# Retention and attention schedule in the mixer: PSUM bank assignment, waits and engine order around the last two input projections

A Trainium2 kernel in raw Bass, reviewed for correctness before it was run.

## The reference

~~~python
import math
import jax, jax.numpy as jnp
from jax import lax
import numpy as np
D_MODEL = 1024
BATCH = 1
SEQ = 256
DEPTH = 2
CHUNK = 64
Q_BLOCK = 128
EPS = 1e-6
DA_HEADS = 4
DA_HEAD_DIM = 32
DA_V_DIM = 2 * DA_HEAD_DIM
DA_WIDTH = DA_HEADS * DA_V_DIM
DA_QK = DA_HEADS * 2 * DA_HEAD_DIM
SSM_HEADS = 8
SSM_HEAD_DIM = 64
SSM_WIDTH = SSM_HEADS * SSM_HEAD_DIM
SSM_STATE = 64
SSM_GROUPS = 2
SSM_CONV = 4
SSM_CONV_CH = SSM_WIDTH + 2 * SSM_GROUPS * SSM_STATE
RET_HEADS = 4
RET_KEY_DIM = 64
RET_V_DIM = 64
RET_WIDTH = RET_HEADS * RET_V_DIM
RET_QK = RET_HEADS * RET_KEY_DIM
ROPE_BASE = 10000.0
MIX_WIDTH = DA_WIDTH + SSM_WIDTH + RET_WIDTH
IN_SIZES = (DA_QK, DA_QK, DA_WIDTH,
            SSM_WIDTH, SSM_CONV_CH, SSM_HEADS,
            RET_QK, RET_QK, RET_WIDTH, RET_WIDTH)
IN_TOTAL = sum(IN_SIZES)
REL_BUCKETS = 32
REL_MAX_DIST = 128
FFN_DENSE = 2752
N_EXPERTS = 8
TOP_K = 2
FFN_EXPERT = 3584
N_DENSE_LAYERS = (DEPTH + 1) // 2
N_MOE_LAYERS = DEPTH // 2
kernel_name = "hybrid_diffattn_ssd_retention_moe"
def _split_points():
    pts, acc = [], 0
    for n in IN_SIZES[:-1]:
        acc += n
        pts.append(acc)
    return pts
def rmsnorm(x, g):
    xf = x.astype(jnp.float32)
    y = xf * lax.rsqrt(jnp.mean(xf * xf, axis=-1, keepdims=True) + EPS)
    return (y * g.astype(jnp.float32)).astype(x.dtype)
def t5_bucket(rel):
    half = REL_BUCKETS // 2
    max_exact = half // 2
    ret = jnp.where(rel > 0, half, 0)
    n = jnp.abs(rel)
    nf = jnp.maximum(n, 1).astype(jnp.float32)
    large = max_exact + (jnp.log(nf / max_exact) / math.log(REL_MAX_DIST / max_exact)
                         * (half - max_exact)).astype(jnp.int32)
    large = jnp.minimum(large, half - 1)
    return ret + jnp.where(n < max_exact, n, large)
def rotary(u):
    s, dh = u.shape[1], u.shape[-1]
    inv = 1.0 / (ROPE_BASE ** (jnp.arange(0, dh, 2, dtype=jnp.float32) / dh))
    ang = jnp.arange(s, dtype=jnp.float32)[:, None] * inv[None, :]
    cos = jnp.cos(ang)[None, :, None, :]
    sin = jnp.sin(ang)[None, :, None, :]
    u1, u2 = u[..., : dh // 2], u[..., dh // 2:]
    return jnp.concatenate([u1 * cos - u2 * sin, u1 * sin + u2 * cos], axis=-1).astype(u.dtype)
def diff_attention(q, k, v, lam, lam_init, rel_table, head_gain):
    b, s = q.shape[:2]
    nblk = s // Q_BLOCK
    scale = DA_HEAD_DIM ** -0.5
    k_pos = jnp.arange(s)
    qb = q.reshape(b, nblk, Q_BLOCK, DA_HEADS, 2, DA_HEAD_DIM).transpose(1, 0, 2, 3, 4, 5)
    def block(args):
        q_blk, i = args
        q_pos = i * Q_BLOCK + jnp.arange(Q_BLOCK)
        bias = rel_table[t5_bucket(k_pos[None, :] - q_pos[:, None])]
        bias = bias.astype(jnp.float32).transpose(2, 0, 1)
        allowed = (k_pos[None, :] // CHUNK) <= (q_pos[:, None] // CHUNK)
        logits = jnp.einsum('bqhtd,bkhtd->bhtqk', q_blk, k).astype(jnp.float32) * scale
        logits = jnp.where(allowed, logits + bias[None, :, None], -jnp.inf)
        p = jax.nn.softmax(logits, axis=-1)
        attn = p[:, :, 0] - lam * p[:, :, 1]
        return jnp.einsum('bhqk,bkhe->bqhe', attn.astype(v.dtype), v)
    out = lax.map(block, (qb, jnp.arange(nblk)))
    out = out.transpose(1, 0, 2, 3, 4).reshape(b, s, DA_HEADS, DA_V_DIM)
    out = rmsnorm(out, head_gain) * (1.0 - lam_init)
    return out.reshape(b, s, DA_WIDTH)
def causal_dwconv(u, w, bias):
    c = u.shape[-1]
    y = lax.conv_general_dilated(u, w[:, None, :].astype(u.dtype), window_strides=(1,),
                                 padding=[(SSM_CONV - 1, 0)],
                                 dimension_numbers=('NWC', 'WIO', 'NWC'),
                                 feature_group_count=c)
    return y + bias
def ssd_mixer(z, xbc_raw, dt_raw, conv_w, conv_b, dt_bias, a_log, d_skip, norm_g):
    b, s, _ = z.shape
    nc = s // CHUNK
    rep = SSM_HEADS // SSM_GROUPS
    xbc = jax.nn.silu(causal_dwconv(xbc_raw, conv_w, conv_b))
    xs, bm, cm = jnp.split(xbc, [SSM_WIDTH, SSM_WIDTH + SSM_GROUPS * SSM_STATE], axis=-1)
    xs = xs.reshape(b, nc, CHUNK, SSM_HEADS, SSM_HEAD_DIM)
    bm = jnp.repeat(bm.reshape(b, nc, CHUNK, SSM_GROUPS, SSM_STATE), rep, axis=3)
    cm = jnp.repeat(cm.reshape(b, nc, CHUNK, SSM_GROUPS, SSM_STATE), rep, axis=3)
    dt = jax.nn.softplus(dt_raw.astype(jnp.float32) + dt_bias)
    a = (-jnp.exp(a_log) * dt).reshape(b, nc, CHUNK, SSM_HEADS).transpose(0, 3, 1, 2)
    a_cs = jnp.cumsum(a, axis=-1)
    xdt = xs * dt.reshape(b, nc, CHUNK, SSM_HEADS)[..., None]
    causal = jnp.tril(jnp.ones((CHUNK, CHUNK), dtype=bool))
    seg = a_cs[..., :, None] - a_cs[..., None, :]
    lmat = jnp.exp(jnp.where(causal, seg, -jnp.inf))
    cb = jnp.einsum('bclhn,bcshn->bhcls', cm, bm) * lmat
    y_diag = jnp.einsum('bhcls,bcshp->bclhp', cb, xdt)
    decay_states = jnp.exp(a_cs[..., -1:] - a_cs)
    states = jnp.einsum('bclhn,bhcl,bclhp->bchpn', bm, decay_states, xdt)
    chunk_decay = jnp.exp(a_cs[..., -1])
    def step(h, inp):
        st, dec = inp
        return h * dec[..., None, None] + st, h
    h0 = jnp.zeros((b, SSM_HEADS, SSM_HEAD_DIM, SSM_STATE), states.dtype)
    _, prev = lax.scan(step, h0, (states.transpose(1, 0, 2, 3, 4), chunk_decay.transpose(2, 0, 1)))
    prev = prev.transpose(1, 0, 2, 3, 4)
    y_off = jnp.einsum('bclhn,bchpn,bhcl->bclhp', cm, prev, jnp.exp(a_cs))
    y = (y_diag + y_off + xs * d_skip[:, None]).reshape(b, s, SSM_WIDTH)
    y = (y * jax.nn.silu(z)).reshape(b, s, SSM_GROUPS, SSM_WIDTH // SSM_GROUPS)
    y = rmsnorm(y, norm_g.reshape(SSM_GROUPS, SSM_WIDTH // SSM_GROUPS))
    return y.reshape(b, s, SSM_WIDTH)
def retention(q, k, v, g, head_gain):
    b, s, _ = q.shape
    nc = s // CHUNK
    q = rotary(q.reshape(b, s, RET_HEADS, RET_KEY_DIM))
    k = rotary(k.reshape(b, s, RET_HEADS, RET_KEY_DIM)) * (RET_KEY_DIM ** -0.5)
    v = v.reshape(b, nc, CHUNK, RET_HEADS, RET_V_DIM)
    q = q.reshape(b, nc, CHUNK, RET_HEADS, RET_KEY_DIM)
    k = k.reshape(b, nc, CHUNK, RET_HEADS, RET_KEY_DIM)
    log_gamma = jnp.log1p(-jnp.power(2.0, -5.0 - jnp.arange(RET_HEADS, dtype=jnp.float32)))
    idx = jnp.arange(CHUNK, dtype=jnp.float32)
    intra_decay = jnp.exp(log_gamma[:, None, None] * jnp.abs(idx[:, None] - idx[None, :]))
    scores = jnp.einsum('bclhd,bcshd->bhcls', q, k) * intra_decay[:, None]
    o_intra = jnp.einsum('bhcls,bcshe->bclhe', scores, v)
    key_decay = jnp.exp(log_gamma[:, None] * (CHUNK - 1 - idx)[None, :])
    kv = jnp.einsum('bcshd,hs,bcshe->bchde', k, key_decay, v)
    chunk_decay = jnp.exp(log_gamma * CHUNK)
    def step(state, kv_c):
        return state * chunk_decay[:, None, None] + kv_c, state
    s0 = jnp.zeros((b, RET_HEADS, RET_KEY_DIM, RET_V_DIM), kv.dtype)
    _, prev = lax.scan(step, s0, kv.transpose(1, 0, 2, 3, 4))
    prev = prev.transpose(1, 0, 2, 3, 4)
    query_decay = jnp.exp(log_gamma[:, None] * (idx + 1.0)[None, :])
    o_cross = jnp.einsum('bclhd,bchde,hl->bclhe', q, prev, query_decay)
    o = (o_intra + o_cross).reshape(b, s, RET_HEADS, RET_V_DIM)
    o = rmsnorm(o, head_gain).reshape(b, s, RET_WIDTH)
    return jax.nn.silu(g) * o
def swiglu(h, w_gate, w_up, w_down):
    return (jax.nn.silu(h @ w_gate) * (h @ w_up)) @ w_down
def moe_swiglu(h, router_w, e_gate, e_up, e_down):
    b, s, d = h.shape
    t = h.reshape(b * s, d)
    logits = (t @ router_w).astype(jnp.float32)
    top_val, top_idx = lax.top_k(logits, TOP_K)
    gates = jax.nn.softmax(top_val, axis=-1)
    combine = jnp.sum(jax.nn.one_hot(top_idx, N_EXPERTS, dtype=jnp.float32) * gates[..., None], axis=1)
    out = jnp.zeros_like(t)
    for e in range(N_EXPERTS):
        y = swiglu(t, e_gate[e], e_up[e], e_down[e])
        out = out + combine[:, e:e + 1].astype(t.dtype) * y
    return out.reshape(b, s, d)
def setup_inputs(seed: int = 0) -> dict:
    key = jax.random.key(seed)
    ks = jax.random.split(key, 32)
    f32 = jnp.float32
    nrm = lambda k, shape, sc: jax.random.normal(k, shape, f32) * sc
    gain = lambda k, shape: 1.0 + 0.02 * jax.random.normal(k, shape, f32)
    dt0 = jnp.exp(jax.random.uniform(ks[13], (DEPTH, SSM_HEADS), f32, math.log(1e-3), math.log(1e-1)))
    return {
        "x": nrm(ks[0], (BATCH, SEQ, D_MODEL), 1.0),
        "w_in": nrm(ks[1], (DEPTH, D_MODEL, IN_TOTAL), D_MODEL ** -0.5),
        "w_out": nrm(ks[2], (DEPTH, MIX_WIDTH, D_MODEL), MIX_WIDTH ** -0.5),
        "attn_norm": gain(ks[3], (DEPTH, D_MODEL)),
        "ffn_norm": gain(ks[4], (DEPTH, D_MODEL)),
        "final_norm": gain(ks[5], (D_MODEL,)),
        "rel_bias": nrm(ks[6], (REL_BUCKETS, DA_HEADS), 0.3),
        "lambda_q1": nrm(ks[7], (DEPTH, DA_HEAD_DIM), 0.1),
        "lambda_k1": nrm(ks[8], (DEPTH, DA_HEAD_DIM), 0.1),
        "lambda_q2": nrm(ks[9], (DEPTH, DA_HEAD_DIM), 0.1),
        "lambda_k2": nrm(ks[10], (DEPTH, DA_HEAD_DIM), 0.1),
        "da_head_norm": gain(ks[11], (DEPTH, DA_V_DIM)),
        "conv_w": nrm(ks[12], (DEPTH, SSM_CONV, SSM_CONV_CH), SSM_CONV ** -0.5),
        "conv_b": nrm(ks[14], (DEPTH, SSM_CONV_CH), 0.02),
        "dt_bias": dt0 + jnp.log(-jnp.expm1(-dt0)),
        "a_log": jnp.log(jax.random.uniform(ks[15], (DEPTH, SSM_HEADS), f32, 1.0, 16.0)),
        "d_skip": 1.0 + 0.1 * jax.random.normal(ks[16], (DEPTH, SSM_HEADS), f32),
        "ssm_norm": gain(ks[17], (DEPTH, SSM_WIDTH)),
        "ret_head_norm": gain(ks[18], (DEPTH, RET_V_DIM)),
        "w_gate": nrm(ks[19], (N_DENSE_LAYERS, D_MODEL, FFN_DENSE), D_MODEL ** -0.5),
        "w_up": nrm(ks[20], (N_DENSE_LAYERS, D_MODEL, FFN_DENSE), D_MODEL ** -0.5),
        "w_down": nrm(ks[21], (N_DENSE_LAYERS, FFN_DENSE, D_MODEL), FFN_DENSE ** -0.5),
        "router_w": nrm(ks[22], (N_MOE_LAYERS, D_MODEL, N_EXPERTS), D_MODEL ** -0.5),
        "e_gate": nrm(ks[23], (N_MOE_LAYERS, N_EXPERTS, D_MODEL, FFN_EXPERT), D_MODEL ** -0.5),
        "e_up": nrm(ks[24], (N_MOE_LAYERS, N_EXPERTS, D_MODEL, FFN_EXPERT), D_MODEL ** -0.5),
        "e_down": nrm(ks[25], (N_MOE_LAYERS, N_EXPERTS, FFN_EXPERT, D_MODEL), FFN_EXPERT ** -0.5),
    }
def reference(x, w_in, w_out, attn_norm, ffn_norm, final_norm, rel_bias,
              lambda_q1, lambda_k1, lambda_q2, lambda_k2, da_head_norm,
              conv_w, conv_b, dt_bias, a_log, d_skip, ssm_norm, ret_head_norm,
              w_gate, w_up, w_down, router_w, e_gate, e_up, e_down):
    b, s, _ = x.shape
    split_pts = _split_points()
    for layer in range(DEPTH):
        h = rmsnorm(x, attn_norm[layer])
        proj = h @ w_in[layer]
        (da_q, da_k, da_v, ssm_z, ssm_xbc, ssm_dt,
         ret_q, ret_k, ret_v, ret_g) = jnp.split(proj, split_pts, axis=-1)
        lam_init = 0.8 - 0.6 * math.exp(-0.3 * layer)
        lam = (jnp.exp(jnp.sum(lambda_q1[layer] * lambda_k1[layer]).astype(jnp.float32))
               - jnp.exp(jnp.sum(lambda_q2[layer] * lambda_k2[layer]).astype(jnp.float32)) + lam_init)
        out_a = diff_attention(da_q.reshape(b, s, DA_HEADS, 2, DA_HEAD_DIM),
                               da_k.reshape(b, s, DA_HEADS, 2, DA_HEAD_DIM),
                               da_v.reshape(b, s, DA_HEADS, DA_V_DIM),
                               lam, lam_init, rel_bias, da_head_norm[layer])
        out_b = ssd_mixer(ssm_z, ssm_xbc, ssm_dt, conv_w[layer], conv_b[layer], dt_bias[layer],
                          a_log[layer], d_skip[layer], ssm_norm[layer])
        out_c = retention(ret_q, ret_k, ret_v, ret_g, ret_head_norm[layer])
        mix = jnp.concatenate([out_a.astype(x.dtype), out_b.astype(x.dtype), out_c.astype(x.dtype)], axis=-1)
        x = x + mix @ w_out[layer]
        h = rmsnorm(x, ffn_norm[layer])
        if layer % 2 == 0:
            i = layer // 2
            x = x + swiglu(h, w_gate[i], w_up[i], w_down[i])
        else:
            i = layer // 2
            x = x + moe_swiglu(h, router_w[i], e_gate[i], e_up[i], e_down[i])
    return rmsnorm(x, final_norm)
_drawn_inputs = setup_inputs
def setup_inputs(seed=0):
    import zlib
    import numpy as np
    out = dict(_drawn_inputs(seed))
    spreads = {}
    factors = {'final_norm': 7.312,
     'lambda_k2': 12.552,
     'ret_head_norm': 4.657,
     'ffn_norm': 3.086,
     'lambda_q1': 3.01,
     'lambda_k1': 3.033,
     'da_head_norm': 7.601,
     'conv_b': 2.722,
     'ssm_norm': 3.908}
    for name, (base, spread) in spreads.items():
        noise = np.random.default_rng([zlib.crc32(name.encode()), seed]).standard_normal(out[name].shape)
        drawn = base * np.exp(spread * noise) if base else spread * noise
        out[name] = __import__('jax').numpy.asarray(drawn.astype(out[name].dtype))
    for name, factor in factors.items():
        out[name] = (out[name] * factor).astype(out[name].dtype)
    return out
~~~

## The kernel before

This version passed the check below.

Parts that the change does not touch are left out, as marked.

~~~python
import math
from contextlib import ExitStack
import numpy as np
import concourse.bass as bass
from concourse import mybir
from concourse.alu_op_type import AluOpType as ALU
F32 = mybir.dt.float32
F32R = mybir.dt.float32r
I32 = mybir.dt.int32
U32 = mybir.dt.uint32
ACT = mybir.ActivationFunctionType
AX = mybir.AxisListType
P = 128
D = 1024
S = 256
TB = S // P
KC = D // P
DEPTH = 2
EPS = 1e-6
CHUNK = 64
DA_H, DA_D = 4, 32
SSM_H, SSM_G, SSM_N, SSM_P = 8, 2, 64, 64
HG = SSM_H // SSM_G
SSM_W = SSM_H * SSM_P
CONV = 4
CONV_CH = SSM_W + 2 * SSM_G * SSM_N
CC = CONV_CH // P
RET_H, RET_D = 4, 64
IN_TOTAL = 3 * 256 + SSM_W + CONV_CH + SSM_H + 4 * 256
BUCKETS = 32
FFN = 2752
NE = 8
FE = 3584
DA_OFF, SSM_OFF, RET_OFF = 0, 256, 768
UW = 2048
NST, NSP = 6, 3
KH = KC // 2
TW = 512
C_Z = 768
C_XBC = C_Z + SSM_W
C_DT = C_XBC + CONV_CH
C_RQ = C_DT + SSM_H
RANGES = [(C_XBC, 512, 512), (C_XBC + 512, 264, 256), (0, 512, 512), (C_RQ, 512, 0), (512, 512, 0),
          (C_RQ + 512, 512, 0), (1024, 256, 0)]
NR = len(RANGES)
R_XS, R_BCD, R_QK, R_RQK, R_VZ, R_RVG, R_Z = range(NR)
OUT_PAIRS = (3, 0, 1, 2)
CONV_PARTS = range(0, 4), range(4, 6)
DENSE = [(f, min(TW, FFN - f)) for f in range(0, FFN, TW)]
ND = len(DENSE)
ET = FE // TW
ROWS = dict(dt_bias=(0, 8), a_log=(8, 8), d_skip=(16, 8), ret=(24, 64), da=(88, 64), lam=(152, 128), ssm=(280, 512))
ROW_W = 792
SKEW = 512
# ... lines 55 to 103 left out
EU = expert_units()
NEU = len(EU)
assert NEU % NST == 0 and NEU % NSP == 0
HEAD = 2
# ... lines 108 to 118 left out
UNITS = plan()
U0 = len(UNITS)
FIRST = {u: i for i, u in enumerate(UNITS)}
def trunk(nc, a):
    ctx = ExitStack()
    with ctx:
        def sb(name, shape, dt=F32, stack=ctx):
            return stack.enter_context(nc.sbuf_tensor(name, shape, dt))
        def sem(name):
            return ctx.enter_context(nc.semaphore(name))
# ... lines 129 to 205 left out
        ps = ctx.enter_context(nc.psum_tensor("ps", [P, 8, 512], F32))
        skew = nc.dram_tensor("skew_scratch", (DA_H, P + 1, SKEW), F32, kind="Internal").ap()
# ... lines 208 to 255 left out
        def logits(tb):
            w = P * (tb + 1)
            flat = xn.rearrange("p b d -> p (b d)") if tb else big[:, 0:8 * w]
            return flat.rearrange("p (i k) -> p i k", i=8)
        def map_t(tb):
            return big[:, 0:8 * P] if tb else score_t[:, 6 * P:10 * P]
        def after(kind, layer, t, half=1):
# ... lines 263 to 265 left out
        COMB = (2, 3, 6, 7)
        ALL_ROWS = [(b, 4 + b) for b in range(4)]
        RET_ROWS, DA_ROWS, SSM_ROWS = [(3, 4)], [(0, 5)], [(1, 6), (2, 7)]
# ... lines 269 to 315 left out
        def _(pool):
# ... lines 317 to 321 left out
            pool.dma_start(conv_par.rearrange("p l c w -> p (l c w)"), a["p_conv"]).then_inc(s["par_in"], 16)
            pool.dma_start(ret_w.rearrange("p h c -> p (h c)"), a["c_ret"]).then_inc(s["par_in"], 16)
            pool.dma_start(score_t[:, 0:384], a["c_mask"]).then_inc(s["par_in"], 16)
            pool.wait_ge(s["bias_copied"], 1)
            pool.dma_start(skew[:, 0:P, :].rearrange("h p w -> p h w"), big.rearrange("p (h w) -> p h w", h=DA_H)) \
# ... lines 327 to 338 left out
        def _(act):
            act.dma_start(const[:], a["c_const"]).then_inc(s["const_in"], 16)
            act.dma_start(gains.rearrange("p n k -> p (n k)"), a["p_gains"]).then_inc(s["const_in"], 16)
            nxt = [0]
            def split_hi(n=1):
                for _ in range(n):
                    u = nxt[0]
# ... lines 346 to 352 left out
                    nc.scalar.activation(w_hi[p0:p0 + np_, u % NSP, 0:cols], stage[p0:p0 + np_, u % NST, 0:cols],
                                         ACT.Copy).then_inc(hi_done, 1)
            def copy(out, in_):
                return nc.scalar.activation(out, in_, ACT.Copy)
            def norm_roots(m):
# ... lines 358 to 369 left out
            def transposed_hi(first, pairs, gain):
                for i, (b, bank) in enumerate(pairs):
# ... lines 372 to 376 left out
                    last.then_inc(s["hi_t"], 1)
            def evict(layer, r):
                pair = 2 * (r % 2)
                act.wait_ge(used, after("in", layer, r))
# ... lines 381 to 392 left out
                else:
# ... lines 394 to 396 left out
                    last = copy(dst[:, 1, :], ps[:, pair + 1, 0:w])
                last.then_inc(s["evicted"], 1)
            def ssd_tap(c, part):
                act.wait_ge(s["evicted"], NR * c + part + 1)
                act.wait_ge(s["par_in"], 16 * 5)
                for cc in CONV_PARTS[part]:
# ... lines 403 to 413 left out
            def ssd_tokens(c):
# ... lines 415 to 417 left out
                for i, (dst, src) in enumerate(((xs[:, 0, :], ps[:, 7, :]), (xs[:, 1, :], ps[:, 4, :]),
                                                (b_tok[:], ps[:, 5, 0:P]))):
                    act.wait_ge(s["xs_t"], 3 * c + i + 1)
                    copy(dst, src).then_inc(s["xs_read"], 1)
            def ssd_weights(c):
                for q in range(4):
# ... lines 424 to 434 left out
            def ssd_state(c):
                act.wait_ge(s["st_done"], c + 1)
                copy(state[:], ps[:, 4, 0:HG * SSM_P]).then_inc(s["st_read"], 1)
            def ret_gate(c):
                act.wait_ge(s["evicted"], NR * c + R_RVG + 1)
                nc.scalar.activation(rvg[:, :, 256:512], rvg[:, :, 256:512], ACT.Silu).then_inc(s["g_silu"], 1)
            def ssd_gate(c):
                act.wait_ge(s["evicted"], NR * (c + 1))
                nc.scalar.activation(vz[:, :, 256:768], vz[:, :, 256:768], ACT.Silu).then_inc(s["z_silu"], 1)
            def ssd_norm(c):
                act.wait_ge(s["y_ready"], c + 1)
                for tb in range(TB):
                    for g in range(SSM_G):
                        i = 2 * tb + g
                        sl = slice(256 * g, 256 * g + 256)
                        last = nc.scalar.activation(xs[:, tb, sl], xdt[:, tb, sl], ACT.Square,
                                                    accum_out=y_ss[:, i:i + 1])
                last.then_inc(s["y_sq"], 1)
            def ssd_root(c):
                act.wait_ge(s["y_ms_ready"], c + 1)
                nc.scalar.activation(y_ms, y_ms, ACT.Sqrt).then_inc(s["y_root"], 1)
            def ret_transposed(c):
                act.wait_ge(s["rt_done"], c + 1)
                for i in range(2):
                    last = copy(r_t[:, 2 * i:2 * i + 2, :], ps[:, 2 + i, :].rearrange("p (c t) -> p c t", c=2))
                last.then_inc(s["rt_read"], 1)
            def ret_out(c):
                act.wait_ge(s["ro_done"], c + 1)
                copy(raw_flat[:, 0:512], ps[:, 3, :]).then_inc(s["ro_read"], 1)
            def ret_root(c):
                act.wait_ge(s["r_ms_ready"], c + 1)
                nc.scalar.activation(r_ms, r_ms, ACT.Sqrt).then_inc(s["r_root"], 1)
            def attend_exp(c, tb):
                n = 2 * c + tb
                act.wait_ge(s["lg_ready"], n + 1)
                for i in range(8):
                    blk = logits(tb)[:, i, :]
                    last = nc.scalar.activation(blk, blk, ACT.Exp, bias=n_max[tb][:, i:i + 1],
                                                accum_out=p_sum[tb][:, i:i + 1])
                last.then_inc(s["p_exp"], 1)
            def attend_maps(c, tb):
                n = 2 * c + tb
                act.wait_ge(s["at_t"], n + 1)
                for i in range(tb + 1):
                    last = copy(map_t(tb)[:, i * 512:(i + 1) * 512], ps[:, i, :])
                last.then_inc(s["at_read"], 1)
            def attend_rows(c, tb):
                n = 2 * c + tb
                act.wait_ge(s["ao_done"], n + 1)
                act.wait_ge(s["at_ready"], n + 1)
                for h in range(DA_H):
                    last = nc.scalar.activation(qk_flat[:, 256 * tb + 64 * h:256 * tb + 64 * h + 64],
                                                ps[:, (1, 2)[tb], 64 * h:64 * h + 64], ACT.Copy,
                                                scale=p_inv[tb][:, 2 * h:2 * h + 1])
                last.then_inc(s["ao_read"], 1)
            def attend_root(c):
                act.wait_ge(s["a_ms_ready"], c + 1)
                nc.scalar.activation(a_ms, a_ms, ACT.Sqrt).then_inc(s["a_root"], 1)
            def parameters():
                act.wait_ge(s["lam_in"], 1)
                nc.scalar.activation(lam_e, lam_sum, ACT.Exp)
                for layer in range(DEPTH):
                    last = nc.scalar.activation(row(layer, "a_log"), row(layer, "a_log"), ACT.Exp)
                last.then_inc(s["lam_exp"], 1)
            for c in range(DEPTH):
                norm_roots(2 * c)
                if c:
                    split_hi(2)
                else:
                    split_hi(1)
                    act.wait_ge(s["const_in"], 32)
                transposed_hi(12 * c, ALL_ROWS[:2], 2 * c)
                if c == 0:
                    split_hi(1)
                transposed_hi(12 * c + 2, ALL_ROWS[2:], 2 * c)
                if c == 0:
                    split_hi(1)
                    parameters()
                split_hi(1)
                evict(c, R_XS)
                split_hi(1)
                ssd_tap(c, 0)
                if c == 0:
                    act.wait_ge(s["bias_rows"], 1)
                    for h in range(DA_H):
                        last = copy(big[:, h * SKEW:(h + 1) * SKEW], ps[:, 4 + h, :])
                    last.then_inc(s["bias_copied"], 1)
                split_hi(1)
                evict(c, R_BCD)
                split_hi(1)
                ssd_tap(c, 1)
                ssd_decay(c)
                ssd_silu(c, 0)
                split_hi(1)
                evict(c, R_QK)
                split_hi(1)
                ssd_silu(c, 1)
                split_hi(1)
                attend_exp(c, 0)
                evict(c, R_RQK)
                split_hi(1)
                split_hi(1)
                attend_exp(c, 1)
                evict(c, R_VZ)
                split_hi(1)
                ret_transposed(c)
                ssd_tokens(c)
                attend_maps(c, 0)
                split_hi(1)
                ssd_weights(c)
                evict(c, R_RVG)
                split_hi(1)
                attend_rows(c, 0)
                ret_gate(c)
                split_hi(1)
                ssd_state(c)
                evict(c, R_Z)
                split_hi(1)
                ssd_gate(c)
                attend_maps(c, 1)
                ret_out(c)
                attend_rows(c, 1)
                ret_root(c)
                ssd_norm(c)
                attend_root(c)
                transposed_hi(12 * c + 4, RET_ROWS, None)
                transposed_hi(12 * c + 5, DA_ROWS, None)
                ssd_root(c)
                transposed_hi(12 * c + 6, SSM_ROWS, None)
                split_hi(1)
                norm_roots(2 * c + 1)
                split_hi(1)
                transposed_hi(12 * c + 8, ALL_ROWS, 2 * c + 1)
                split_hi(2)
                if c == 0:
                    for t in range(ND):
                        cols = (4 if DENSE[t][1] == TW else 2) * S
                        split_hi(2)
                        act.wait_ge(used, after("gate", 0, t))
                        if t >= 1:
                            act.wait_ge(s["hid_ready"], t)
                        nc.scalar.activation(sil[:, 0:cols], ps[:, 0:2, :].rearrange("p b c -> p (b c)")[:, 0:cols],
                                             ACT.Silu).then_inc(s["silu_done"], 1)
                        split_hi(2)
                        act.wait_ge(s["hid_ready"], t + 1)
                        if t >= 2:
                            act.wait_ge(used, after("down", 0, t - 2))
                        copy(hid_hi[:, t % 2, 0:cols], hid[:, 0:cols]).then_inc(s["hid_hi_done"], 1)
                        if t >= 1:
                            split_hi(2)
            def split(q, j):
                at = (U0 + j) % NST
                act.wait_ge(landed[at], (q * (NEU // NST) + ((U0 + j) // NST + 1)) * 16)
                act.wait_ge(used, q * NEU + (U0 + j - NSP + 1))
                copy(w_hi[:, (U0 + j) % NSP, :], stage[:, at, :]).then_inc(hi_done, 1)
            act.wait_ge(s["rows_ready"], 5 * DEPTH)
            copy(xn_hi[:], xn[:]).then_inc(s["xn_hi_done"], 1)
            for j in range(NSP):
                split(0, j)
# ... lines 594 to 606 left out
            def expert(q, last):
                for j, kind, t, half in step_units(last):
                    if j == NEU - 1:
                        act.wait_ge(used, q * NEU + (U0 + NEU))
                        for i in range(2):
                            copy(y_hi[:, i * TW:(i + 1) * TW], ps[:, 4 + i, :]).then_inc(s["y_hi_done"], 1)
                    if kind == "gate" and half == 1:
                        gate_silu(q + j // NEU, t)
                    if (kind == "gate" and half == 1 and t >= 1) or (kind, t, half) == ("down", ET - 2, 0):
                        turned = t - 1 if kind == "gate" else ET - 1
                        act.wait_ge(s["hid_t"], q * ET + (turned + 1))
                        copy(hid_hi[:, turned % 2, 0:TW], ps[:, 2, :]).then_inc(s["hid_hi_done"], 1)
                    if j + NSP < NEU or not last:
                        split(q, j + NSP)
# ... lines 621 to 640 left out
        def _(dve):
# ... lines 642 to 673 left out
            def transposed_lo(first, pairs, gain):
                for i, (b, bank) in enumerate(pairs):
# ... lines 676 to 683 left out
                    last.then_inc(s["hT_ready"], 1)
            def per_head(v, heads, width):
                return v.rearrange("p (h o) -> p h o", o=1).to_broadcast([P, heads, width])
            def ssd_dt(c):
                dve.wait_ge(s["evicted"], NR * c + R_BCD + 1)
                flat = dt_raw.rearrange("p b h -> p (b h)")
                rb = row(c, "dt_bias").rearrange("p (o h) -> p o h", o=1).to_broadcast([P, TB, SSM_H])
# ... lines 691 to 725 left out
            def ssd_inputs(c):
# ... lines 727 to 732 left out
                dve.wait_ge(s["exp_cum"], c + 1)
                tt(heads[4], heads[2], per_head(exp_suffix, SSM_H, SSM_P), ALU.mult).then_inc(s["dec_ready"], 1)
                skip = per_head(row(c, "d_skip"), SSM_H, SSM_P)
                for tb in range(TB):
# ... lines 737 to 765 left out
                            y_ms[:, 2 * tb + g:2 * tb + g + 1], row(c, "ssm")[:, 256 * g:256 * g + 256],
                            ALU.mult, ALU.mult)
                last.then_inc(s["rows_ready"], 1)
            def ret_rotate(c):
                dve.wait_ge(s["evicted"], NR * c + R_RQK + 1)
                u = rqk.rearrange("p b (h n d) -> p b h n d", h=8, n=2)
                rot = raw_flat[:, 0:1024].rearrange("p (b h n d) -> p b h n d", b=TB, h=8, n=2)
                tmp = raw_flat[:, 1024:1536].rearrange("p (b h d) -> p b h d", b=TB, h=8)
                wide = [P, TB, 8, 32]
                tt(rot[:, :, :, 0, :], u[:, :, :, 0, :], cos.to_broadcast(wide), ALU.mult)
                tt(rot[:, :, :, 1, :], u[:, :, :, 0, :], sin.to_broadcast(wide), ALU.mult)
                link(tt(tmp, u[:, :, :, 1, :], sin.to_broadcast(wide), ALU.mult))
                link(tt(rot[:, :, :, 0, :], rot[:, :, :, 0, :], tmp, ALU.subtract))
                link(tt(tmp, u[:, :, :, 1, :], cos.to_broadcast(wide), ALU.mult))
                tt(rot[:, :, :, 1, :], rot[:, :, :, 1, :], tmp, ALU.add).then_inc(s["rot_ready"], 1)
            def ret_decay(c, heads):
                for h in heads:
                    dve.wait_ge(s["sc_done"], RET_H * c + h + 1)
                    tt(score_t[:, h * 384:(h + 1) * 384], ps[:, 2 + h % 2, 0:384], ret_w[:, h, :],
                       ALU.mult).then_inc(s["sc_read"], 1)
            def head_norm(o, sq, ms, gain, ready, root, c):
                link(tt(sq, o, o, ALU.mult))
                link(nc.vector.reduce_sum(ms, sq.rearrange("p (n d) -> p n d", d=64), axis=AX.X))
                nc.vector.tensor_scalar(ms, ms, 1.0 / 64, EPS, ALU.mult, ALU.add).then_inc(s[ready], 1)
                dve.wait_ge(s[root], c + 1)
                link(nc.vector.reciprocal(ms, ms))
                o3 = o.rearrange("p (n d) -> p n d", d=64)
                link(tt(o3, o3, per_head(ms, 8, 64), ALU.mult))
                return o3, gain.rearrange("p (o d) -> p o d", o=1).to_broadcast([P, 8, 64])
            def ret_out(c):
                dve.wait_ge(s["ro_read"], c + 1)
                o3, g = head_norm(raw_flat[:, 0:512], raw_flat[:, 512:1024], r_ms, row(c, "ret"),
                                  "r_ms_ready", "r_root", c)
                link(tt(o3, o3, g, ALU.mult))
                dve.wait_ge(s["g_silu"], c + 1)
                tt(xn[:, :, RET_OFF:RET_OFF + 256], raw_flat[:, 0:512].rearrange("p (b d) -> p b d", b=TB),
                   rvg[:, :, 256:512], ALU.mult).then_inc(s["rows_ready"], 1)
            def attend_logits(c, tb):
# ... lines 804 to 826 left out
            def attend_out(c):
                dve.wait_ge(s["ao_read"], 2 * c + 2)
                o3, g = head_norm(qk_flat[:, 0:512], qk_flat[:, 512:1024], a_ms, row(c, "da"),
                                  "a_ms_ready", "a_root", c)
# ... lines 831 to 850 left out
            for c in range(DEPTH):
# ... lines 852 to 872 left out
                ssd_conv(c, 1, 2)
                ssd_softplus(c)
                ssd_conv(c, 1, 1)
                ssd_conv(c, 1, 0)
                split_lo(1)
                if c == 0:
                    dve.wait_ge(s["skew_in"], 16 * 8)
                    link(tt(bias[:], bias[:], score_t[:, 0:384].rearrange("p (o c) -> p o c", o=1)
                            .to_broadcast([P, DA_H, 384]), ALU.add))
                split_lo(1)
                attend_logits(c, 0)
                split_lo(1)
                attend_logits(c, 1)
                ret_rotate(c)
                split_lo(1)
                split_lo(2)
                ssd_masks(c)
                attend_maps(c, 0)
                ssd_inputs(c)
                split_lo(1)
                ssd_weights(c)
                split_lo(1)
                attend_maps(c, 1)
                split_lo(1)
                ret_decay(c, (0, 1))
                ret_decay(c, (2, 3))
                ssd_out(c)
                ret_out(c)
                attend_out(c)
                transposed_lo(12 * c + 4, RET_ROWS, None)
                transposed_lo(12 * c + 5, DA_ROWS, None)
                ssd_norm(c)
                split_lo(1)
                transposed_lo(12 * c + 6, SSM_ROWS, None)
                split_lo(1)
                for r in range(2):
                    if r == 0:
                        dve.wait_ge(s["out_first"], 2 * c + 1)
                    else:
                        dve.wait_ge(used, after("out", c, OUT_PAIRS[-1], 0))
                    for tb in range(TB):
                        xx = x[:, tb, r * TW:(r + 1) * TW]
                        last = tt(xx, xx, ps[:, 2 * r + tb, :], ALU.add)
                    last.then_inc(s["x_ready"], 1)
                norm_rows(2 * c + 1)
                split_lo(1)
                transposed_lo(12 * c + 8, ALL_ROWS, 2 * c + 1)
                split_lo(2)
                if c == 0:
                    for t in range(ND):
                        cols = (4 if DENSE[t][1] == TW else 2) * S
                        split_lo(3)
                        dve.wait_ge(used, after("up", 0, t))
# ... lines 926 to 936 left out
                    for n in range(2):
                        if n == 0:
                            dve.wait_ge(s["out_first"], 2)
                        else:
                            dve.wait_ge(used, after("down", 0, ND - 1))
                        for tb in range(TB):
# ... lines 943 to 1060 left out
        def _(pe):
# ... lines 1062 to 1067 left out
            def mm3(out, lhs, rhs, start, stop):
                mm(out, lhs[0], rhs[0], start, False)
                mm(out, lhs[0], rhs[1], False, False)
                return mm(out, lhs[1], rhs[0], False, stop)
            def mm(out, lhsT, rhs, start=True, stop=True):
                return nc.tensor.matmul(out, lhsT, rhs, start=start, stop=stop, skip_group_check=True)
            def transpose_rows(pairs):
# ... lines 1075 to 1082 left out
            def h_all(k):
                return [h[:, k, :] for h in (hT_hi, hT_lo)]
            def project(c, r, half):
                pair = 2 * (r % 2)
                c0, width, tcols = RANGES[r]
                if r >= 2 and half == 0:
                    pe.wait_ge(s["evicted"], NR * c + r - 1)
                    if r == R_RVG:
                        pe.wait_ge(s["rt_read"], c + 1)
# ... lines 1092 to 1111 left out
            def ssd_first(c):
# ... lines 1113 to 1115 left out
                mm(ps[:, 4, 8:16], tri_le, a_dt[:, 1, :])
                mm(ps[:, 4, 16:24], tri_gt, a_dt[:, 0, :]).then_inc(s["cum_done"], 1)
                pe.wait_ge(s["conv_silu"], 2 * (c + 1))
                for g in range(SSM_G):
# ... lines 1120 to 1130 left out
                pe.wait_ge(s["cb_read"], c + 1)
                nc.tensor.transpose(ps[:, 5, 0:P], xbc[:, 4, 0:P], ident).then_inc(s["xs_t"], 1)
            def ssd_rowcum(c):
                for q in range(4):
# ... lines 1135 to 1137 left out
                    for j in range(HG):
                        h = HG * g + j
                        last = mm(ps[:, (6, 7, 4, 5)[q], j * P:(j + 1) * P],
                                  a_dt[:, tb, h:h + 1].to_broadcast([P, P]), tri_le)
                    last.then_inc(s["rowcum"], 1)
            def ssd_second(c):
                pe.wait_ge(s["m_ready"], 4 * c + 4)
                pe.wait_ge(s["dec_ready"], c + 1)
                for g in range(SSM_G):
                    last = mm(ps[64 * g:64 * g + 64, 4, 0:256], b_tok[:, 64 * g:64 * g + 64],
                              xdec[:, 256 * g:256 * g + 256])
                last.then_inc(s["st_done"], 1)
                for tb in range(TB):
                    for h in range(SSM_H):
                        i = 8 * tb + h
                        last = mm(ps[:, 6 + tb, 64 * h:64 * h + 64], big[:, i * P:(i + 1) * P],
                                  xdt[:, tb, 64 * h:64 * h + 64])
                last.then_inc(s["ydiag"], 1)
            def ssd_offset(c):
                pe.wait_ge(s["st_read"], c + 1)
                for g in range(SSM_G):
                    last = mm(ps[:, 5 - g, 0:256], xbc[64 * g:64 * g + 64, 5, P:S], state[64 * g:64 * g + 64, :])
                last.then_inc(s["yoff"], 1)
            def toeplitz():
                pe.wait_ge(s["hT_ready"], 4)
                pe.wait_ge(s["onehot_in"], 32)
                for h in range(DA_H):
                    last = mm(ps[:, 4 + h, :], qk_t[0:BUCKETS, 2, h:h + 1].to_broadcast([BUCKETS, P]),
                              qk_t[0:BUCKETS, 0:2, :].rearrange("p a b -> p (a b)"))
                last.then_inc(s["bias_rows"], 1)
            def ret_turn(c):
                pe.wait_ge(s["evicted"], NR * c + R_RQK + 1)
                pe.wait_ge(s["rot_ready"], c + 1)
                rot = raw_flat[:, 0:1024].rearrange("p (b d) -> p b d", b=TB)
                for i in range(4):
                    for tb in range(TB):
                        at = (i % 2) * S + tb * P
                        last = nc.tensor.transpose(ps[:, 2 + i // 2, at:at + P], rot[:, tb, i * P:(i + 1) * P], ident)
                last.then_inc(s["rt_done"], 1)
            def ret_scores(c, heads):
                pe.wait_ge(s["rt_read"], c + 1)
                pe.wait_ge(s["evicted"], NR * c + R_RVG + 1)
                for h in heads:
                    rr, ch, bank = slice(64 * (h % 2), 64 * (h % 2) + 64), h // 2, 2 + h % 2
                    if h >= 2:
                        pe.wait_ge(s["sc_read"], RET_H * c + h - 1)
                    mm(ps[:, bank, 0:S], r_t[rr, 2 + ch, 0:P], r_t[rr, ch, :])
                    mm(ps[:, bank, S:S + P], r_t[rr, 2 + ch, P:S], r_t[rr, ch, P:S]).then_inc(s["sc_done"], 1)
            def ret_values(c):
                pe.wait_ge(s["sc_read"], RET_H * (c + 1))
                for h in range(RET_H):
                    sc = score_t[:, h * 384:(h + 1) * 384]
                    v = [rvg[:, tb, 64 * h:64 * h + 64] for tb in range(TB)]
                    mm(ps[:, 3, 64 * h:64 * h + 64], sc[:, 0:P], v[0])
                    out = ps[:, 3, 256 + 64 * h:256 + 64 * h + 64]
                    mm(out, sc[:, P:S], v[0], True, False)
                    last = mm(out, sc[:, S:S + P], v[1], False, True)
                last.then_inc(s["ro_done"], 1)
            def attend_scores(c, tb):
                w = P * (tb + 1)
                if tb == 0:
                    pe.wait_ge(s["bias_copied"], 1)
                    pe.wait_ge(s["evicted"], NR * c + R_QK + 1)
                else:
                    pe.wait_ge(s["sc_free"], 2 * c + 1)
                for i in range(8):
                    rr = slice(32 * (i % 4), 32 * (i % 4) + 32)
                    last = mm(ps[:, 4 + i % 4, (i // 4) * w:(i // 4 + 1) * w], qk_t[rr, i // 4, tb * P:(tb + 1) * P], qk_t[rr, 2 + i // 4, 0:w])
                last.then_inc(s["a_sc"], 1)
            def attend_turn(c, tb):
                pe.wait_ge(s["at_ready"], 2 * c + tb + 1)
                pe.wait_ge(s["evicted"], NR * c + (R_VZ, R_Z)[tb] + 1)
                if tb:
                    pe.wait_ge(s["ao_read"], 2 * c + 1)
                for i in range(DA_H * (tb + 1)):
                    h, kb = divmod(i, tb + 1)
                    last = nc.tensor.transpose(ps[:, i // 4, (i % 4) * P:(i % 4 + 1) * P],
                                               logits(tb)[:, 2 * h, kb * P:(kb + 1) * P], ident)
                last.then_inc(s["at_t"], 1)
            def attend_values(c, tb):
                pe.wait_ge(s["at_read"], 2 * c + tb + 1)
                for h in range(DA_H):
                    for kb in range(tb + 1):
                        i = h * (tb + 1) + kb
                        last = mm(ps[:, (1, 2)[tb], 64 * h:64 * h + 64], map_t(tb)[:, i * P:(i + 1) * P],
                                  vz[:, kb, 64 * h:64 * h + 64], kb == 0, kb == tb)
                last.then_inc(s["ao_done"], 1)
            def project_out(c, i):
                pe.wait_ge(s["hT_ready"], 12 * c + 4 + i + 1)
                b = OUT_PAIRS[i]
                w = unit(D)
                for n in range(2):
                    for tb in range(TB):
                        for k in range(2):
                            last = mm3(ps[:, 2 * n + tb, :], h_cols(2 * b + k, tb),
                                       [v[:, k, n * TW:(n + 1) * TW] for v in w], i == 0 and k == 0, i == 3 and k == 1)
                    if i == 3 and n == 0:
                        last.then_inc(s["out_first"], 1)
                last.then_inc(used, 1)
            def dense(c):
                for t in range(ND + 1):
                    if t < ND:
                        width = DENSE[t][1]
                        cols = range(0, TW, P) if width == TW else (0, width - P)
                        for base, read in ((0, "silu_done"), (2, "hid_ready")):
                            if t >= 1:
# ... lines 1244 to 1254 left out
                    if t >= 1:
# ... lines 1256 to 1258 left out
                        for half in range(2):
                            w = unit(D)
                            rr = slice(0, P) if full or half == 0 else slice(P // 2, P)
                            chunks = [(2 * half, 0), (2 * half + 1, 1)] if full else [(half, 0)]
                            end = tt_ == ND - 1 and half == 1
                            for n in range(2):
                                for i, k in chunks:
                                    for tb in range(TB):
                                        hh = [v[rr, tt_ % 2, i * S + tb * P:i * S + (tb + 1) * P]
                                              for v in (hid_hi, hid_lo)]
                                        last = mm3(ps[:, 4 + 2 * tb + n, :], hh,
                                                   [v[rr, k, n * TW:(n + 1) * TW] for v in w],
                                                   tt_ == 0 and i == 0, end)
                                if end and n == 0:
# ... lines 1273 to 1275 left out
            for c in range(DEPTH):
                pe.wait_ge(s["rows_ready"], 5 * c + 1)
                transpose_rows(ALL_ROWS)
                project(c, R_XS, 0)
                project(c, R_XS, 1)
                if c == 0:
                    toeplitz()
                project(c, R_BCD, 0)
                project(c, R_BCD, 1)
                project(c, R_QK, 0)
                project(c, R_QK, 1)
                project(c, R_RQK, 0)
                attend_scores(c, 0)
                project(c, R_RQK, 1)
                attend_scores(c, 1)
                project(c, R_VZ, 0)
                project(c, R_VZ, 1)
                ret_turn(c)
                ssd_first(c)
                project(c, R_RVG, 0)
                attend_turn(c, 0)
                ssd_rowcum(c)
                project(c, R_RVG, 1)
                attend_values(c, 0)
                project(c, R_Z, 0)
                ret_scores(c, (0, 1))
                ssd_second(c)
                project(c, R_Z, 1)
                ret_scores(c, (2, 3))
                ssd_offset(c)
                attend_turn(c, 1)
                ret_values(c)
                attend_values(c, 1)
                pe.wait_ge(s["y_read"], c + 1)
                pe.wait_ge(s["rows_ready"], 5 * c + 2)
                transpose_rows(RET_ROWS)
                pe.wait_ge(s["rows_ready"], 5 * c + 3)
                transpose_rows(DA_ROWS)
                project_out(c, 0)
                pe.wait_ge(s["rows_ready"], 5 * c + 4)
                transpose_rows(SSM_ROWS)
                project_out(c, 1)
                project_out(c, 2)
                project_out(c, 3)
                pe.wait_ge(s["rows_ready"], 5 * c + 5)
                transpose_rows(ALL_ROWS)
                if c == 0:
                    dense(c)
            pe.wait_ge(s["hT_ready"], 12 * DEPTH)
            w = unit(NE)
            for k in range(KC):
# ... lines 1327 to 1329 left out
            for tb in range(TB):
                last = nc.tensor.transpose(ps[:, 1, tb * NE:(tb + 1) * NE], logit_t[0:NE, tb * P:(tb + 1) * P],
                                           ident[0:NE, 0:NE])
            last.then_inc(s["logit_done"], 1)
            pe.wait_ge(s["gap_ready"], 1)
            mm(ps[:, 0, 0:NE], tri_lt, mask2[:, 0, :])
            mm(ps[:, 0, NE:2 * NE], ones, mask2[:, 0, :], True, False)
            mm(ps[:, 0, NE:2 * NE], tri_lt, mask2[:, 1, :], False, True)
            mm(ps[:, 0, 16:24], ones, mask2[:, 0, :], True, False)
            mm(ps[:, 0, 16:24], ones, mask2[:, 1, :], False, True).then_inc(s["pos_done"], 1)
            pe.wait_ge(s["xn_lo_done"], 1)
            def gather(q):
# ... lines 1342 to 1356 left out
            def up_or_gate(q, j):
# ... lines 1358 to 1360 left out
                if half == 0:
                    pe.wait_ge(s["silu_done" if kind == "gate" else "hid_ready"], q * ET + (ND + t))
                if kind == "gate" and t % ET == 0:
                    pe.wait_ge(s["gath_ready"], q * 2 + (2 * (j // NEU) + half + 1))
# ... lines 1365 to 1424 left out
INPUTS = ("x", "w_in", "w_out", "final_norm", "rel_bias", "w_gate", "w_up", "w_down", "router_w", "e_gate", "e_up",
          "e_down")
def kernel(**inputs):
# ... lines 1428 to 1439 left out
    aps = {n: nc.dram_tensor(n + "_dram", v.shape, mybir.dt.from_np(v.dtype), kind="ExternalInput").ap()
           for n, v in arrays.items()}
    aps["out"] = nc.dram_tensor("out_dram", (1, S, D), F32, kind="ExternalOutput").ap()
# ... lines 1443 to 1446 left out
~~~

## The change

The change starts the retention score products earlier and overlaps them with the input projections and the attention maps. Each retention head gets its own PSUM bank, the second attention block's transposes move to banks 2 and 3, and the retention values move to bank 1. The second half of the z projection and its eviction then no longer hold up the second attention block's transposes and maps and the retention values. The ScalarE and VectorE programs are reordered to match, so the retention rows can be finished and transposed before the SSD and attention tails.

~~~diff
--- before.py
+++ after.py
@@ -459,9 +459,9 @@
                     last = copy(r_t[:, 2 * i:2 * i + 2, :], ps[:, 2 + i, :].rearrange("p (c t) -> p c t", c=2))
                 last.then_inc(s["rt_read"], 1)
             def ret_out(c):
                 act.wait_ge(s["ro_done"], c + 1)
-                copy(raw_flat[:, 0:512], ps[:, 3, :]).then_inc(s["ro_read"], 1)
+                copy(raw_flat[:, 0:512], ps[:, 1, :]).then_inc(s["ro_read"], 1)
             def ret_root(c):
                 act.wait_ge(s["r_ms_ready"], c + 1)
                 nc.scalar.activation(r_ms, r_ms, ACT.Sqrt).then_inc(s["r_root"], 1)
             def attend_exp(c, tb):
@@ -475,9 +475,9 @@
             def attend_maps(c, tb):
                 n = 2 * c + tb
                 act.wait_ge(s["at_t"], n + 1)
                 for i in range(tb + 1):
-                    last = copy(map_t(tb)[:, i * 512:(i + 1) * 512], ps[:, i, :])
+                    last = copy(map_t(tb)[:, i * 512:(i + 1) * 512], ps[:, 2 * tb + i, :])
                 last.then_inc(s["at_read"], 1)
             def attend_rows(c, tb):
                 n = 2 * c + tb
                 act.wait_ge(s["ao_done"], n + 1)
@@ -547,18 +547,18 @@
                 attend_rows(c, 0)
                 ret_gate(c)
                 split_hi(1)
                 ssd_state(c)
-                evict(c, R_Z)
-                split_hi(1)
-                ssd_gate(c)
                 attend_maps(c, 1)
                 ret_out(c)
+                evict(c, R_Z)
+                ssd_gate(c)
                 attend_rows(c, 1)
                 ret_root(c)
+                split_hi(1)
                 ssd_norm(c)
+                transposed_hi(12 * c + 4, RET_ROWS, None)
                 attend_root(c)
-                transposed_hi(12 * c + 4, RET_ROWS, None)
                 transposed_hi(12 * c + 5, DA_ROWS, None)
                 ssd_root(c)
                 transposed_hi(12 * c + 6, SSM_ROWS, None)
                 split_hi(1)
@@ -780,9 +780,9 @@
                 tt(rot[:, :, :, 1, :], rot[:, :, :, 1, :], tmp, ALU.add).then_inc(s["rot_ready"], 1)
             def ret_decay(c, heads):
                 for h in heads:
                     dve.wait_ge(s["sc_done"], RET_H * c + h + 1)
-                    tt(score_t[:, h * 384:(h + 1) * 384], ps[:, 2 + h % 2, 0:384], ret_w[:, h, :],
+                    tt(score_t[:, h * 384:(h + 1) * 384], ps[:, h, 0:384], ret_w[:, h, :],
                        ALU.mult).then_inc(s["sc_read"], 1)
             def head_norm(o, sq, ms, gain, ready, root, c):
                 link(tt(sq, o, o, ALU.mult))
                 link(nc.vector.reduce_sum(ms, sq.rearrange("p (n d) -> p n d", d=64), axis=AX.X))
@@ -887,20 +887,20 @@
                 split_lo(1)
                 split_lo(2)
                 ssd_masks(c)
                 attend_maps(c, 0)
+                ret_decay(c, (0, 1))
                 ssd_inputs(c)
                 split_lo(1)
                 ssd_weights(c)
                 split_lo(1)
+                ret_decay(c, (2, 3))
                 attend_maps(c, 1)
                 split_lo(1)
-                ret_decay(c, (0, 1))
-                ret_decay(c, (2, 3))
+                ret_out(c)
                 ssd_out(c)
-                ret_out(c)
+                transposed_lo(12 * c + 4, RET_ROWS, None)
                 attend_out(c)
-                transposed_lo(12 * c + 4, RET_ROWS, None)
                 transposed_lo(12 * c + 5, DA_ROWS, None)
                 ssd_norm(c)
                 split_lo(1)
                 transposed_lo(12 * c + 6, SSM_ROWS, None)
@@ -1175,22 +1175,21 @@
                         last = nc.tensor.transpose(ps[:, 2 + i // 2, at:at + P], rot[:, tb, i * P:(i + 1) * P], ident)
                 last.then_inc(s["rt_done"], 1)
             def ret_scores(c, heads):
                 pe.wait_ge(s["rt_read"], c + 1)
-                pe.wait_ge(s["evicted"], NR * c + R_RVG + 1)
+                pe.wait_ge(s["evicted"], NR * c + (R_VZ if heads[0] == 0 else R_RVG) + 1)
                 for h in heads:
-                    rr, ch, bank = slice(64 * (h % 2), 64 * (h % 2) + 64), h // 2, 2 + h % 2
-                    if h >= 2:
-                        pe.wait_ge(s["sc_read"], RET_H * c + h - 1)
+                    rr, ch, bank = slice(64 * (h % 2), 64 * (h % 2) + 64), h // 2, h
                     mm(ps[:, bank, 0:S], r_t[rr, 2 + ch, 0:P], r_t[rr, ch, :])
                     mm(ps[:, bank, S:S + P], r_t[rr, 2 + ch, P:S], r_t[rr, ch, P:S]).then_inc(s["sc_done"], 1)
             def ret_values(c):
                 pe.wait_ge(s["sc_read"], RET_H * (c + 1))
+                pe.wait_ge(s["ao_read"], 2 * c + 1)
                 for h in range(RET_H):
                     sc = score_t[:, h * 384:(h + 1) * 384]
                     v = [rvg[:, tb, 64 * h:64 * h + 64] for tb in range(TB)]
-                    mm(ps[:, 3, 64 * h:64 * h + 64], sc[:, 0:P], v[0])
-                    out = ps[:, 3, 256 + 64 * h:256 + 64 * h + 64]
+                    mm(ps[:, 1, 64 * h:64 * h + 64], sc[:, 0:P], v[0])
+                    out = ps[:, 1, 256 + 64 * h:256 + 64 * h + 64]
                     mm(out, sc[:, P:S], v[0], True, False)
                     last = mm(out, sc[:, S:S + P], v[1], False, True)
                 last.then_inc(s["ro_done"], 1)
             def attend_scores(c, tb):
@@ -1205,18 +1204,18 @@
                     last = mm(ps[:, 4 + i % 4, (i // 4) * w:(i // 4 + 1) * w], qk_t[rr, i // 4, tb * P:(tb + 1) * P], qk_t[rr, 2 + i // 4, 0:w])
                 last.then_inc(s["a_sc"], 1)
             def attend_turn(c, tb):
                 pe.wait_ge(s["at_ready"], 2 * c + tb + 1)
-                pe.wait_ge(s["evicted"], NR * c + (R_VZ, R_Z)[tb] + 1)
-                if tb:
-                    pe.wait_ge(s["ao_read"], 2 * c + 1)
+                pe.wait_ge(s["sc_read"], RET_H * c + (1, 4)[tb])
                 for i in range(DA_H * (tb + 1)):
                     h, kb = divmod(i, tb + 1)
-                    last = nc.tensor.transpose(ps[:, i // 4, (i % 4) * P:(i % 4 + 1) * P],
+                    last = nc.tensor.transpose(ps[:, 2 * tb + i // 4, (i % 4) * P:(i % 4 + 1) * P],
                                                logits(tb)[:, 2 * h, kb * P:(kb + 1) * P], ident)
                 last.then_inc(s["at_t"], 1)
             def attend_values(c, tb):
                 pe.wait_ge(s["at_read"], 2 * c + tb + 1)
+                if tb == 0:
+                    pe.wait_ge(s["sc_read"], RET_H * c + 2)
                 for h in range(DA_H):
                     for kb in range(tb + 1):
                         i = h * (tb + 1) + kb
                         last = mm(ps[:, (1, 2)[tb], 64 * h:64 * h + 64], map_t(tb)[:, i * P:(i + 1) * P],
@@ -1291,21 +1290,21 @@
                 project(c, R_VZ, 0)
                 project(c, R_VZ, 1)
                 ret_turn(c)
                 ssd_first(c)
+                ret_scores(c, (0, 1))
                 project(c, R_RVG, 0)
                 attend_turn(c, 0)
                 ssd_rowcum(c)
                 project(c, R_RVG, 1)
                 attend_values(c, 0)
                 project(c, R_Z, 0)
-                ret_scores(c, (0, 1))
+                ret_scores(c, (2, 3))
                 ssd_second(c)
-                project(c, R_Z, 1)
-                ret_scores(c, (2, 3))
-                ssd_offset(c)
                 attend_turn(c, 1)
                 ret_values(c)
+                project(c, R_Z, 1)
+                ssd_offset(c)
                 attend_values(c, 1)
                 pe.wait_ge(s["y_read"], c + 1)
                 pe.wait_ge(s["rows_ready"], 5 * c + 2)
                 transpose_rows(RET_ROWS)
~~~

## The check

The check is the build for the chip, then a run in the instruction-level simulator with its race detector on. The run must end, and the outputs must be finite and agree with the reference within bounds. The ways it can end:

A. it passes
B. a data race: two accesses to the same memory (SBUF, PSUM or DRAM) that nothing orders, a PSUM bank conflict among them
C. a semaphore race: a wait that different increments can meet, or an increment or clear that is not ordered with a wait and can change what the wait sees
D. deadlock or hang: instructions wait on each other for ever, whether the build finds the cycle, the simulator stops, or the run times out
E. NaN or inf turns up in an output or on the way
F. wrong values: finite, but they differ from the reference by more than the check allows
G. a read of memory that was never written or still holds another tile's data, or an access out of bounds
H. the build refuses the kernel: no space, an operand or instruction that the hardware rules do not allow, or a check of the builder such as low-precision accumulation
I. the chip stops the program with an error

## The review, before the run

**Banks 0 and 1.** Both hold `R_VZ` first. `ret_scores(c, (0, 1))` waits for `R_VZ + 1` evictions before writing banks 0 and 1.
- `attend_turn(c, 0)` reuses bank 0 after `sc_read` reaches 4c+1, so head 0 has been read.
- `attend_values(c, 0)` reuses bank 1 after `sc_read` reaches 4c+2, so head 1 has been read.
- `ret_values` reuses bank 1 after `ao_read` reaches 2c+1, which is `attend_rows(c, 0)`.

**Least trusted: `R_Z` while `ret_values` uses bank 1.** `ret_values` runs between `project(c, R_Z, 0)` and `project(c, R_Z, 1)`. If the second token block of `R_Z` lived in bank 1, the partial sum would be destroyed, and half 1 would race `ret_out` reading `ps[:, 1, :]`.
- The body of `project` and the `R_Z` branch of `evict` are not shown. The visible `ps[:, pair + 1, 0:w]` is a warning sign.
- The earlier version argues against the fault. It ran `project(c, R_Z, 0)` directly after `attend_values(c, 0)` had filled bank 1. The only visible wait there is on `R_VZ` evicted, which does not cover `attend_rows(c, 0)`.
- Unless a wait is hidden, that passing version needs `R_Z` to stay out of bank 1. Its 2 × 256 columns fit bank 0 exactly.
- The old `attend_turn(c, 1)` waited separately for `R_Z` evicted (bank 0) and `ao_read` (bank 1), which fits this layout.
- Under it, bank 0 is untouched between the halves, and `at_read` frees it beforehand.

**Banks 2 and 3.** `ret_turn` is released by `rt_read` before `R_RVG`. Heads 2 and 3 wait for `R_RVG + 1` evictions. `attend_turn(c, 1)` waits for `sc_read` 4c+4. `attend_maps` reads `2 * tb + i`, the same banks. `attend_values(c, 1)` takes bank 2 after `at_read`.

**Before `project_out`.** Banks 0 to 3 are free. `ro_read` is behind `rows_ready` 5c+2, `ao_read` 2c+2 is behind 5c+3, and the `R_Z` eviction precedes `attend_rows(c, 1)` on ScalarE.

**`score_t`.** `map_t(0)` is columns 768:1280. Heads 0 and 1 write 0:768, which is disjoint, so decaying them early is safe. Heads 2 and 3 write 768:1536, but their `sc_done` comes from matmuls issued after `attend_values(c, 0)`. A hidden use of columns 0:768 by the SSD masks would break this; none is visible.

**`big` and `xn`.** `attend_maps(c, 1)` writes `big` only after `at_t`, which follows `ssd_second` on TensorE. `ret_out` writes `xn` only after `ro_read`, which follows `attend_turn(c, 1)`.

**Shared rows.** `ret_values` may overlap the in-place Silu of `rvg[:, :, 256:512]`, and `attend_values(c, 1)` may overlap that of `vz[:, :, 256:768]`. The reads are columns 0:256, so the bytes are disjoint.

**Progress.**
- Per layer, `R_Z` is units 12 and 13. By the visible counts in layer 0, the 13th and 14th hi splits both precede ScalarE `ssd_weights`.
- Hi split 16 needs unit 12 used, and that comes before `ret_scores(c, (2, 3))`. The moved split 17 needs unit 13 used, which `evict(c, R_Z)` already required.
- VectorE `ret_out` blocks on `r_root`. ScalarE reaches `ret_root` after the `R_Z` eviction and `attend_rows(c, 1)`, neither of which needs VectorE beyond `ret_out`.
- `attend_root` moves after the RET transposes on ScalarE, and `attend_out` moves likewise on VectorE. There is no cycle.

**Counts.** `sc_done` and `sc_read` rise four per layer in head order. `rows_ready` keeps the order RET, DA, SSM. Each of these has one incrementing engine.

**Accumulation.** The Trainium skill's PSUM page says a starting matmul clears written bits across the whole bank. In bank 1, each retention pair finishes before the next start, so this is safe.

**Numerics.** The arithmetic is unchanged, and reads match writes for each moved bank.

Chances: A 0.70, B 0.13, C 0.01, D 0.05, E 0.01, F 0.07, G 0.01, H 0.01, I 0.01.

Forecast: A.

## The result

The version passed the check.

## An earlier try

An earlier version of this change deadlocked:

~~~text
DeadlockException: Deadlock detected!
simulate(): machine quiescent with 35 timeline(s) still parked — deadlock:
  core 0 I-1194: parked on SemWait { wait: SyncWait { sync_type: semaphore, id: 182, ant_name: Some("a_ms_ready"), wait_mode: sem_ge_imm, wait_value: Some(1), wait_reg: None }, receive_overhead_ns: 8 }
  core 0 I-1196: parked on DeviceAcquire { device: Engine { engine: Activation, component: WAIT_STAGE }, role: OTHER, parts: DeviceParts { mask: 65535, mode: 0 } }
  core 0 I-1197: parked on DeviceAcquire { device: Engine { engine: Activation, component: WAIT_STAGE }, role: OTHER, parts: DeviceParts { mask: 65535, mode: 0 } }
  core 0 I-1199: parked on DeviceAcquire { device: Engine { engine: Activation, component: WAIT_STAGE }, role: OTHER, parts: DeviceParts { mask: 65535, mode: 0 } }
  core 0 I-1200: parked on DeviceAcquire { device: Engine { engine: Activation, component: WAIT_STAGE }, role: OTHER, parts: DeviceParts { mask: 65535, mode: 0 } }
  core 0 I-1202: parked on DeviceAcquire { device: Engine { engine: Activation, component: WAIT_STAGE }, role: OTHER, parts: DeviceParts { mask: 65535, mode: 0 } }
[cut]
~~~

From that version to this one:

~~~diff
--- before.py
+++ after.py
@@ -550,20 +550,20 @@
                 ssd_state(c)
                 attend_maps(c, 1)
                 ret_out(c)
                 evict(c, R_Z)
                 ssd_gate(c)
                 attend_rows(c, 1)
                 ret_root(c)
                 split_hi(1)
                 ssd_norm(c)
+                transposed_hi(12 * c + 4, RET_ROWS, None)
                 attend_root(c)
-                transposed_hi(12 * c + 4, RET_ROWS, None)
                 transposed_hi(12 * c + 5, DA_ROWS, None)
                 ssd_root(c)
                 transposed_hi(12 * c + 6, SSM_ROWS, None)
                 split_hi(1)
                 norm_roots(2 * c + 1)
                 split_hi(1)
                 transposed_hi(12 * c + 8, ALL_ROWS, 2 * c + 1)
                 split_hi(2)
                 if c == 0:
~~~

## Which parts matter

Each of these was run through the same check:

- the change without its part at lines 463 to 479 (from `copy(raw_flat[:, 0:512], ps[:, 3, :]).then_inc(s["ro_read"], 1)`) of the kernel before: failed with a data race ("PsumBankConflict: PSUM bank conflict (core 0): Activation READ(ps) and the earlier PE WRITE(ps) both use PSUM bank 1, partitions 0-31, and nothing orders them: the earlier instruction is PE instruction #584 and engine Activation is only synchronized with PE instructions through #574. Two engines may not access one 2048-byte PSUM bank within the same 32-partition quadrant at the same time, reads included and whether or not their bytes overlap (here partitions 0-127 on PE and 0-127 on Activation): the bank is one single-ported RAM per partition and the har")
- the change without its part at lines 1179 to 1188 (from `pe.wait_ge(s["evicted"], NR * c + R_RVG + 1)`) of the kernel before: deadlocked ("DeadlockException: Deadlock detected! / simulate(): machine quiescent with 26 timeline(s) still parked — deadlock: /   core 0 I-1117: parked on SemWait { wait: SyncWait { sync_type: semaphore, id: 178, ant_name: Some("at_t"), wait_mode: sem_ge_imm, wait_value: Some(1), wait_reg: None }, receive_overhead_ns: 8 }")
- the change without its part at lines 1191 to 1214 (from `mm(ps[:, 3, 64 * h:64 * h + 64], sc[:, 0:P], v[0])`) of the kernel before: failed with a data race ("PsumBankConflict: PSUM bank conflict (core 0): PE WRITE(ps) and the earlier DVE READ(ps) both use PSUM bank 0, partitions 0-31, and nothing orders them: the earlier instruction is DVE instruction #100 and engine PE is only synchronized with DVE instructions through #99. Two engines may not access one 2048-byte PSUM bank within the same 32-partition quadrant at the same time, reads included and whether or not their bytes overlap (here partitions 0-127 on DVE and 0-127 on PE): the bank is one single-ported RAM per partition and the hardware does not arbitr")

## Why

The change lets three in-order engines run retention earlier. It holds because every bank's next writer is ordered after that bank's last reader, and because ScalarE, VectorE and TensorE meet the moved steps in one order.

**Banks 0 and 1, early scores.** `ret_scores(c, (0, 1))` now stands before `project(c, R_RVG, 0)` on TensorE, so beside `rt_read` it waits for the eviction of `R_VZ`, which held banks 0 and 1. For `c = 0` that is five evictions. With the part at lines 1179 to 1188 left out, the old wait for `R_RVG`, six evictions, stays. On TensorE that wait precedes `project(c, R_RVG, 0)` and `attend_turn(c, 0)`. On ScalarE `attend_maps(c, 0)` precedes `evict(c, R_RVG)`. TensorE then waits for an eviction of a product it has yet to issue, and ScalarE for `at_t`. That run deadlocked on `at_t`, value 1.

**Bank 0, from VectorE back to TensorE.** `attend_turn(c, 0)` transposes into bank 0, which `ret_decay` reads for head 0. The new line `pe.wait_ge(s["sc_read"], RET_H * c + (1, 4)[tb])` orders them. Without the part at lines 1191 to 1214, the run stopped on a TensorE write against a VectorE read in bank 0, which fits this pair.

**Banks 2 and 3, second attention block.** `attend_turn(c, 1)` now runs between the two halves of `R_Z`, whose partial sum, by the layout the review inferred, lies in bank 0. It therefore moves to `2 * tb + i // 4`, after all four `sc_read` increments of the layer. `attend_maps` must follow with `ps[:, 2 * tb + i, :]`, and `ret_out` with bank 1. With the part at lines 463 to 479 left out, ScalarE read bank 1 against a TensorE write. The best fit is the old `attend_maps(c, 1)` meeting `ret_values`.

**Bank 1, retention values.** `ret_values` writes where `attend_values(c, 0)` left its result. The wait `pe.wait_ge(s["ao_read"], 2 * c + 1)` puts it after `attend_rows(c, 0)`. Dropping that wait alone: not run.

**The tail order.** In the earlier try ScalarE ran `attend_root(c)` and then `transposed_hi(12 * c + 4, RET_ROWS, None)`. VectorE ran `transposed_lo` of the same rows and then `attend_out(c)`, which raises `a_ms_ready`. ScalarE parked on `a_ms_ready`, value 1. It had already passed `ssd_norm`, so `y_ready` had been raised, most likely in VectorE's `ssd_out`, whose body is not shown, and only the RET low parts stood between `ssd_out` and `attend_out`. The low parts evidently need the high parts, so each engine held what the other wanted. Swapping the two ScalarE lines is the only difference, and the run passes.

**The middle order.** TensorE issues `ssd_second`, `attend_turn(c, 1)`, `ret_values`, `project(c, R_Z, 1)`, `ssd_offset`, `attend_values(c, 1)`. ScalarE consumes in step: `ssd_state`, `attend_maps(c, 1)`, `ret_out`, `evict(c, R_Z)`, `attend_rows(c, 1)`. The old `R_Z` wait in `attend_turn(c, 1)` would now precede the product it waits for. That slip alone: not run; the run that kept it, with other old lines, stopped earlier on bank 0.

**`score_t`.** Heads 0 and 1 use columns 0:768 and `map_t(0)` uses 768:1280. Heads 2 and 3 overlap it, but their scores follow `attend_values(c, 0)` on TensorE. Decaying all four heads early: not run.

**Not settled.** The reports give instruction numbers, not functions. VectorE's parked instruction is cut, and most of the body of `transposed_lo` is not shown, nor is the bank layout of `R_Z` in `project` and `evict`. The new wait in `attend_values` was not removed alone.

## On a chip

No chip run is shown. The PSUM page of the Trainium skill says that the hardware does not arbitrate two engines in one bank and quadrant, so the chip rests on the same semaphore waits the race detector accepted. The page's clearing rule, a whole bank in the quadrants that a starting matmul writes, raises no visible conflict with the new order, since no visible matmul starts a group in bank 0 between the two halves of `R_Z`; the start flags inside `project` are not shown.

## The review in hindsight

The forecast was right. The deciding step was walking each bank from last reader to next writer and naming the wait, such as `sc_read` at 4c+1 for bank 0. One of the runs with a part left out fits a missing wait of just this kind, and another stops on a bank conflict that fits a reader left in its old bank.

Its least trusted place, the layout of `R_Z`, was handled well. It argued from the passing version, where `project(c, R_Z, 0)` followed a filled bank 1 with no visible wait for that bank's reader, that `R_Z` stays out of bank 1. The pass agrees with that.

The real weakness is the tail. The review says `attend_root` moves after the RET transposes "and `attend_out` moves likewise on VectorE. There is no cycle." It does not say why the VectorE move needs the ScalarE one. Of these two moves the earlier try made only the VectorE one and deadlocked, so this was a delicate point of the engine order. Writing the two engines' tails side by side, with `a_ms_ready` and the high and low parts as links, would have closed it by argument rather than by statement.

## What to carry to other kernels

When a step moves on one in-order engine, write the sequences of all engines side by side and check that no engine waits for a signal whose sender is itself held by a wait for something the first engine raises only later; a move made on VectorE only deadlocked here. When a wait travels with a step, check that the work it waits for is not now issued later on the same engine. When a result moves to another PSUM bank, change writer, reader and the wait for the bank's previous reader together: leaving out the reader side gave a bank conflict, and so did leaving out a new wait together with two of the writers' moves.
